# Matrix product plus bias, then tanh, by nested seven-product block multiplication

A Trainium2 kernel in Tile, and a series of changes to it. Each change is traced through the code, then its result is given.

The 4096 by 4096 output is cut into four column blocks of 1024 and sixteen row pairs of 256. Apart from the first three pairs of block 0, which `visit` and `down` multiply directly, each item of `items` is formed from the seven products `m1` to `m7`, and for the pairs listed in `partner` some products are split once more by `twice`. TensorE accumulates fp16 operands in eight PSUM banks, VectorE forms operand sums and block combinations, ScalarE copies banks and applies tanh, GpSimd issues the casting loads, and the sync queue moves most stores and the `scratch` traffic. A slot counter places the work: item n has its products at slot 7n plus the positions in `PRODUCTS`, and a slot runs its `work` list, then its products, then its `groups` entry. Under `tc.manual_schedule()` each engine follows this written order, while the framework adds the semaphores and gives tiles the slots of their tags.

## The reference

~~~python
import numpy as np
def setup_inputs():
    m, k, n = 4096, 4096, 4096
    return {
        "a": np.random.randn(m, k).astype(np.float32),
        "b": np.random.randn(k, n).astype(np.float32),
        "bias": np.random.randn(n).astype(np.float32),
    }
def reference(a: np.ndarray, b: np.ndarray, bias: np.ndarray) -> np.ndarray:
    return np.tanh(np.matmul(a, b) + bias)
import numpy as _np_drawn
_drawn = setup_inputs
def setup_inputs():
    _np_drawn.random.seed(43460892)
    return _drawn()
~~~

## The kernel

This version passes the check below.

~~~python
from contextlib import ExitStack
import concourse.bass as bass
import concourse.tile as tile
from concourse import mybir
from concourse._compat import with_exitstack
from concourse.bass import ds
P = 128
QP = 32
NB = 512
NCW = 2 * NB
T = 16
TB = 4
TP = T // 2
PLAIN = 3
WARM = 8
fp32 = mybir.dt.float32
fp16 = mybir.dt.float16
bf16 = mybir.dt.bfloat16
ADD = mybir.AluOpType.add
SUB = mybir.AluOpType.subtract
MUL = mybir.AluOpType.mult
TANH = mybir.ActivationFunctionType.Tanh
COPY = mybir.ActivationFunctionType.Copy
PRODUCTS = {
    0: ("m2", "s2", "b11"),
    2: ("m5", "s5", "b22"),
    4: ("m3", "a11", "d3"),
    5: ("m1", "s1", "d1"),
    6: ("m4", "a22", "d4"),
    8: ("m6", "s6", "e6"),
    10: ("m7", "s7", "e7"),
}
SLOTS = 7
LEAD = 3
FIRST = {0: 6, 2: 0, 4: 4, 5: 5, 6: 2, 8: 8, 10: 10}
LAST = (ds(0, 384), ds(384, 128))
TWICE = {2: ("m3",), 3: ("m3", "m4")}
TWO = {"m3": ("a11", "d3", "c", 0), "m4": ("a22", "d4", "d", 1)}
PLACE = {
    "m3": {"s2": 0, "s5": 1, "s1": 2, "s6": 3, "s7": 0},
    "m4": {"s2": 1, "s5": 2, "s1": 0, "s6": 3, "s7": 1},
}
HALF = (ds(0, NB // 2), ds(NB // 2, NB // 2))
QUADS = ("a11", "a12", "a21", "a22")
ORDER = "ABCCBAABCCBAABCCBAABCCBA"
ROWS = {"A": (0, 1), "B": (2, 3), "C": (4, 5)}
CTILES = (("e7_2", "e6_2"), ("e7_3", "e6_3"))
@with_exitstack
def kernel_body(
    ctx: ExitStack,
    tc: tile.TileContext,
    a: bass.AP,
    b: bass.AP,
    bias: bass.AP,
    out: bass.AP,
):
    nc = tc.nc
    M, K = a.shape
    K2, N = b.shape
    assert (M, K, K2, N) == (4096, 4096, 4096, 4096)
    NC = N // NCW
    NP = M // (2 * P)
    KQ = K // 4
    singles = ctx.enter_context(tc.tile_pool(name="singles", bufs=1))
    bops = ctx.enter_context(tc.tile_pool(name="bops", bufs=1))
    quads = ctx.enter_context(tc.tile_pool(name="quads", bufs=2))
    sums = ctx.enter_context(tc.tile_pool(name="sums", bufs=3))
    wide = ctx.enter_context(tc.tile_pool(name="wide", bufs=8))
    temps = ctx.enter_context(tc.tile_pool(name="temps", bufs=2))
    outs = ctx.enter_context(tc.tile_pool(name="outs", bufs=3))
    psum = ctx.enter_context(tc.tile_pool(name="psum", bufs=1, space=bass.MemoryType.PSUM))
    dram = ctx.enter_context(tc.tile_pool(name="dram", bufs=1, space=bass.MemoryType.DRAM))
    ctx.enter_context(tc.manual_schedule())
    def tt(out_, in0, in1, op):
        nc.vector.tensor_tensor(out=out_, in0=in0, in1=in1, op=op)
    zeros = singles.tile([P, NB], fp16, name="zeros")
    ident = singles.tile([P, P], fp16, name="ident")
    scratch = [dram.tile([P, 4, T, P], fp16, name=f"scratch_{i}") for i in range(NP)]
    def bank(n, s, what):
        two = items[n][2] is not None
        if what == "w":
            return banks[5 + 2 * (n % 2)]
        if what == "z":
            return banks[4 + 2 * (n % 2) + (s if two else 0)]
        return banks[(0 if what == "d" else 2) + (s if two else n % 2)]
    items = []
    for c in range(NC):
        order = list(range(NP)) if c % 2 == 0 else list(range(NP - 1, -1, -1))
        duo = tuple(order[:2])
        if c > 0:
            items += [(c, duo, 0, True), (c, duo, 1, True)]
        items += [(c, (i,), None, False) for i in order[2 if c else PLAIN:-2]]
        duo = tuple(reversed(order[-2:]))
        if c < NC - 1:
            items += [(c, duo, 0, False), (c, duo, 1, False)]
        else:
            items += [(c, (i,), None, False) for i in order[-2:]]
    early = {*range(5, NP - 2, 2), NP - 2, NP - 1}
    partner, twos = {}, {}
    for c in TWICE:
        alone = [n for n, item in enumerate(items) if item[0] == c and item[2] is None]
        partner.update(zip(alone[::2], alone[1::2]))
        twos.update({n: [i for i in TWICE[c] if i == "m3" or n > alone[1]] for n in alone})
    second = {v: k for k, v in partner.items()}
    def by_two(n, what):
        return what in twos.get(n, ())
    def again(n):
        return items[n][3]
    def stays(n):
        return n + 2 < len(items) and items[n + 2][3]
    def natural(n):
        c, pairs, part, _ = items[n]
        return not again(n) and (c == 0 or (c == 1 and pairs[0] not in early))
    def kept(n):
        c, pairs, part, _ = items[n]
        return natural(n) and (c == 1 or pairs[0] in early)
    nat, aset = {}, {}
    def load_nat(n, r):
        c, pairs, part, _ = items[n]
        for u in range(2):
            if n < LEAD:
                tl = wide.tile([P, 4, KQ // 2], fp16, name="nat", tag="wide")
                for q in (0, 2, 1, 3):
                    src = a[ds((2 * pairs[0] + r) * P, P), ds(q * KQ + u * KQ // 2, KQ // 2)]
                    nc.gpsimd.dma_start(
                        out=tl[ds(q * QP, QP), :, :],
                        in_=src.rearrange("(mb p) k -> p mb k", p=QP),
                    )
            elif part is None:
                tl = wide.tile([P, 2, KQ], fp16, name="nat", tag="wide")
                for q in (0, 2, 1, 3):
                    src = a[ds((2 * pairs[0] + r) * P + u * 2 * QP, 2 * QP), ds(q * KQ, KQ)]
                    nc.gpsimd.dma_start(
                        out=tl[ds(q * QP, QP), :, :],
                        in_=src.rearrange("(mb p) k -> p mb k", p=QP),
                    )
            else:
                tl = wide.tile([P, 4, KQ // 2], fp16, name="nat", tag="wide")
                for q in (0, 2, 1, 3):
                    src = a[ds((2 * pairs[u] + r) * P, P), ds(q * KQ + part * KQ // 2, KQ // 2)]
                    nc.gpsimd.dma_start(
                        out=tl[ds(q * QP, QP), :, :],
                        in_=src.rearrange("(mb p) k -> p mb k", p=QP),
                    )
            nat[n, r, u] = tl
    def quad(n, name):
        if name not in aset[n]:
            aset[n][name] = quads.tile([P, T, P], fp16, name=name, tag=name)
        return aset[n][name]
    def transpose(dst, src, lowest):
        nb, tb = src.shape[2], src.shape[3] // QP
        split = [(0, nb, "P mb b (t x) -> P mb b t x")]
        if lowest:
            split = [(0, 1, "P mb b (x t) -> P mb b t x"), (1, nb - 1, split[0][2])]
        for b0, n, order in split:
            if n:
                nc.vector.transpose(
                    dst[:, ds(b0 * tb, n * tb), :].rearrange(
                        "P (b t) (mb p) -> P mb b t p", t=tb, p=QP
                    ),
                    src[:, :, ds(b0, n), :].rearrange(order, t=tb),
                )
    def turn(n, name, u):
        c, pairs, part, _ = items[n]
        r, h = int(name[1]) - 1, int(name[2]) - 1
        src = nat[n, r, u].rearrange("P mb (b h k) -> P mb b h k", h=2, k=TB * QP)[:, :, :, h, :]
        if part is None and n >= LEAD:
            dst = quad(n, name)[:, :, ds(u * 2 * QP, 2 * QP)]
        else:
            dst = quad(n, name)[:, ds(u * TP, TP), :]
        transpose(dst, src, h == 0 and not part and not (u and n < LEAD))
    def stored(n, name):
        c, pairs, part, _ = items[n]
        i = QUADS.index(name)
        if part is None:
            return [(quad(n, name), scratch[pairs[0]][:, i, :, :])]
        return [
            (quad(n, name)[:, ds(s * TP, TP), :], scratch[p][:, i, ds(part * TP, TP), :])
            for s, p in enumerate(pairs)
        ]
    def keep(n, name):
        if kept(n):
            for here, there in stored(n, name):
                nc.sync.dma_start(out=there, in_=here)
    def fetch(n, name):
        for here, there in stored(n, name):
            nc.sync.dma_start(out=here, in_=there)
    def asum(n, name, half=None):
        s = aset[n]
        x, y = {
            "s2": ("a21", "a22"), "s5": ("a12", "a11"), "s1": ("a22", "a11"),
            "s6": ("a21", "a11"), "s7": ("a22", "a12"),
        }[name]
        over = {"s6": "a21", "s7": "a12"}.get(name)
        if half == 1:
            pass
        elif over is None or stays(n):
            s[name] = sums.tile([P, T, P], fp16, name=name, tag="sum")
        else:
            s[name] = s[over]
        ts_ = ds(0, T) if half is None else ds(half * TP, TP)
        tt(s[name][:, ts_], s[x][:, ts_], s[y][:, ts_], SUB)
    bop, raw = {}, {}
    side = bops.tile([P, TB, NCW], fp16, name="side", tag="side")
    def new_bop(name, blk):
        if blk == 0 and name in ("b11", "e6"):
            bop[name, blk] = side[:, :, ds(0 if name == "b11" else NB, NB)]
        else:
            bop[name, blk] = bops.tile([P, TB, NB], fp16, name=f"{name}_{blk}", tag=f"{name}_{blk}")
        return bop[name, blk]
    def load_b(dst, c, blk, h, j, nt=TB):
        off = b.offset + (2 * blk + h) * TB * QP * N + c * NCW + j * NB
        dx, dt = (1, QP) if h or blk else (TB, 1)
        for t in range(0, TB, nt):
            for q in (0, 2, 1, 3):
                src = bass.AP(
                    tensor=b.tensor, offset=off + (q * KQ + t * dt) * N,
                    ap=[[dx * N, QP], [dt * N, nt], [1, NB]],
                )
                nc.gpsimd.dma_start(out=dst[ds(q * QP, QP), ds(t, nt)], in_=src)
    def load_raw(name, c, blk):
        raw[name, blk] = wide.tile([P, TB, NB], fp16, name=name, tag="wide")
        nt = TB // 2 if c == 2 and name == "b21" else TB
        load_b(raw[name, blk], c, blk, *((0, 1) if name == "b12" else (1, 0)), nt)
    def load_op(name, c, blk):
        load_b(new_bop(name, blk), c, blk, *((0, 0) if name == "b11" else (1, 1)))
    def bsum(name, blk):
        x, y, op = {
            "d3": ("b12", "b22", ADD), "d1": ("b11", "b22", SUB), "d4": ("b11", "b21", ADD),
            "e6": ("b11", "b12", ADD), "e7": ("b21", "b22", ADD),
        }[name]
        x, y = (bop[i, blk] if (i, blk) in bop else raw[i, blk] for i in (x, y))
        tt(new_bop(name, blk), x, y, op)
    bias_bc = singles.tile([P, NCW], fp32, name="bias_bc")
    def load_bias(c):
        nb = NB if c == NC - 1 else NCW
        for n0 in range(0, NCW, nb):
            src = bias[ds(c * NCW + n0, nb)]
            nc.sync.dma_start(
                out=bias_bc[:, ds(n0, nb)],
                in_=bass.AP(tensor=src.tensor, offset=src.offset, ap=[[0, P], *src.ap]),
            )
    def bias_parts():
        x = bops.tile([2 * QP, 2, NB], fp32, name="x", tag="d1_1")
        parts = bops.tile([2 * QP, 3, NB], bf16, name="parts", tag="d4_1")
        pick = bops.tile([2 * QP, 2, P], bf16, name="pick", tag="e6_1")
        nc.vector.memset(zeros, 0.0)
        nc.vector.memset(ident, 1.0)
        nc.vector.memset(x[:, 0], 0.0)
        nc.sync.dma_start(out=x[::QP, 0], in_=bias[:NCW].rearrange("(j n) -> j n", n=NB))
        nc.vector.memset(pick, 0.0)
        for j in range(2):
            nc.vector.memset(pick[ds(j * QP, 1), j], 1.0)
        return x, parts, pick
    def split_bias(i, x, parts, pick):
        if i == 0:
            nc.vector.tensor_scalar(
                out=parts[:, 0], in0=x[:, 0], scalar1=3e38, scalar2=-3e38,
                op0=mybir.AluOpType.min, op1=mybir.AluOpType.max,
            )
            tt(x[:, 1], x[:, 0], parts[:, 0], SUB)
        else:
            nc.vector.tensor_copy(parts[:, 1], x[:, 1])
            tt(parts[:, 2], x[:, 1], parts[:, 1], SUB)
    def spread_bias(x, parts, pick):
        ps = [psum.tile([P, NB], fp32, name="spread", tag=f"ps_{4 + j}") for j in range(2)]
        for i in range(3):
            for j in range(2):
                nc.tensor.matmul(ps[j], pick[:, j], parts[:, i], start=i == 0, stop=i == 2)
        for j in range(2):
            nc.scalar.copy(bias_bc[:, ds(j * NB, NB)], ps[j])
    state, asides = {}, {}
    def last_product(n, left, right):
        c, (pair,), part, _ = items[n]
        st = state[n, 0]
        for to, half, queue in ((st["v"], LAST[0], nc.sync), (st["w"], LAST[1], nc.scalar)):
            for t in range(T):
                nc.tensor.matmul(
                    to[:, half], aset[n][left][:, t, :], bop[right, t // TB][:, t % TB, half],
                    start=False, stop=t == T - 1, skip_group_check=True,
                )
            o = new_out()
            nc.scalar.activation(o[:, half], to[:, half], TANH)
            queue.dma_start(
                out=out[ds((2 * pair + 1) * P, P), ds(c * NCW + NB + half.start, half.size)],
                in_=o[:, half],
            )
    def product(n, what, left, right):
        c, pairs, part, _ = items[n]
        for s, pair in enumerate(pairs):
            st = state.setdefault((n, s), {})
            where = {"m2": "z", "m5": "z", "m1": "z", "m7": "z", "m3": "c", "m4": "d", "m6": "v"}[what]
            if n < LEAD:
                where = {"m1": "w", "m7": "w"}.get(what, where)
            st[where] = bank(n, s, where)
            ts_ = range(T) if part is None else range(TP)
            for i, t in enumerate(ts_):
                at = aset[n][left][:, t + s * TP, :]
                tb = t if part is None else part * TP + t
                bt = bop[right, tb // TB][:, tb % TB, :]
                nc.tensor.matmul(
                    st[where], at, bt,
                    start=(what == "m2" or n < LEAD and what == "m1") and i == 0, stop=i == len(ts_) - 1,
                    skip_group_check=True,
                )
            if n < LEAD:
                lead_after(n, what, st)
            else:
                after(n, s, what, st)
    def store(o, pair, r, c, j):
        nc.sync.dma_start(
            out=out[ds((2 * pair + r) * P, P), ds(c * NCW + j * NB, NB)], in_=o
        )
    def new_out():
        return outs.tile([P, NB], fp32, name="o", tag="o")
    def result(src, *where):
        o = new_out()
        nc.scalar.activation(o, src, TANH)
        store(o, *where)
    def after(n, s, what, st):
        c, pairs, part, _ = items[n]
        pair = pairs[s]
        first, last = part in (None, 0), part in (None, 1)
        if what == "m2":
            add21 = bias_bc[:, :NB] if first else asides[pair][0]
            add12 = bias_bc[:, NB:] if first else asides[pair][1]
            st["d"] = bank(n, s, "d")
            if by_two(n, "m4"):
                st["ds"] = temps.tile([P, NB], fp32, name="ds", tag="ds")
                tt(st["ds"], st["z"], add21, ADD)
            else:
                tt(st["d"], st["z"], add21, ADD)
            st["s"] = temps.tile([P, NB], fp32, name="s", tag="sc")
            tt(st["s"], st["z"], add12, SUB)
        elif what == "m5":
            st["c"] = bank(n, s, "c")
            if by_two(n, "m3"):
                tt(st["s"], st["z"], st["s"], SUB)
                if n in second:
                    twice_after(n, "m3")
            else:
                tt(st["c"], st["z"], st["s"], SUB)
        elif what == "m3":
            if last:
                st["cs"] = temps.tile([P, NB], fp32, name="cs", tag="sc")
                nc.scalar.copy(st["cs"], st["c"])
                if not first:
                    tt(st["cs"], st["cs"], asides[pair][2], ADD)
                result(st["c"], pair, 0, c, 1)
            else:
                asides[pair] = [
                    tl[:, i]
                    for tl in (wide.tile([P, 2, NB], fp32, name="aside", tag="wide") for _ in range(2))
                    for i in range(2)
                ]
                nc.scalar.copy(asides[pair][1], st["c"])
        elif what == "m1":
            if last:
                st["v"] = bank(n, s, "v")
                if n in partner:
                    twice(n, "m3", 2)
                if n < len(items) - 1:
                    tt(st["v"], st["cs"], st["z"], SUB)
                else:
                    st["w"] = bank(n - 1, s, "z")
                    for to, half in ((st["v"], LAST[0]), (st["w"], LAST[1])):
                        tt(to[:, half], st["cs"][:, half], st["z"][:, half], SUB)
            else:
                st["v"] = bank(n, s, "v")
                nc.scalar.activation(st["v"], st["z"], COPY, scale=-1.0)
        elif what == "m4":
            if last:
                st["ds"] = temps.tile([P, NB], fp32, name="ds", tag="ds")
                nc.scalar.copy(st["ds"], st["d"])
                if not first:
                    tt(st["ds"], st["ds"], asides[pair][3], ADD)
                result(st["d"], pair, 1, c, 0)
            else:
                nc.scalar.copy(asides[pair][0], st["d"])
        elif what == "m6":
            if last:
                result(st["v"], pair, 1, c, 1)
            else:
                nc.scalar.copy(asides[pair][2], st["v"])
        else:
            if last:
                o = new_out()
                tt(o, st["ds"], st["z"], SUB)
                nc.scalar.activation(o, o, TANH)
                store(o, pair, 0, c, 0)
            else:
                nc.scalar.activation(asides[pair][3], st["z"], COPY, scale=-1.0)
    lefts, rights = [], {}
    def new_right(what, *names):
        for name in names:
            rights[what, name] = wide.tile([P, TP, NB // 2], fp16, name="g", tag="wide")
    def new_lefts():
        lefts[:] = [
            tl[:, ds(i * TP, TP)]
            for tl in (wide.tile([P, T, P], fp16, name="h", tag="wide") for _ in range(2))
            for i in range(2)
        ]
    def quarter(what, r, j, i):
        return bop[TWO[what][1], 2 * r + i][:, :, HALF[j]]
    def twice_right(what, name):
        x, y, op = {
            "d1": ((0, 0), (1, 1), SUB), "d4": ((0, 0), (1, 0), ADD), "d3": ((0, 1), (1, 1), ADD),
            "e6": ((0, 0), (0, 1), ADD), "e7": ((1, 0), (1, 1), ADD),
        }[name]
        over = {"e6": (0, 1), "e7": (1, 0)}.get(name)
        for i in range(2):
            if (what, name) in rights:
                to = rights[what, name][:, ds(i * TB, TB)]
            else:
                to = quarter(what, *over, i)
            tt(to, quarter(what, *x, i), quarter(what, *y, i), op)
    def twice_left(n, what, name):
        left = TWO[what][0]
        p, q = ([aset[i][left][:, ds(h * TP, TP)] for h in range(2)] for i in (n, partner[n]))
        x, y = {
            "s2": (q[0], q[1]), "s5": (p[1], p[0]), "s1": (q[1], p[0]),
            "s6": (q[0], p[0]), "s7": (p[1], q[1]),
        }[name]
        tt(lefts[PLACE[what][name]], x, y, SUB)
    def twice_clear(n, what):
        where = TWO[what][2]
        for i, j in ((n, 1), (partner[n], 0)):
            nc.scalar.copy(bank(i, 0, where)[:, HALF[j]], zeros[:, HALF[0]])
    def twice(n, what, group):
        left_, right_, where, wh = TWO[what]
        p, q = bank(n, 0, where), bank(partner[n], 0, where)
        w = banks[5 + 2 * (n % 2)][:, HALF[wh]]
        def one(to, left, right):
            over = {"e6": (0, 1), "e7": (1, 0)}.get(right, right)
            for t in range(TP):
                if isinstance(left, str):
                    at = lefts[PLACE[what][left]][:, t]
                else:
                    at = aset[left[0]][left_][:, left[1] * TP + t]
                if (what, right) in rights:
                    bt = rights[what, right][:, t]
                else:
                    bt = quarter(what, *over, t // TB)[:, t % TB]
                nc.tensor.matmul(
                    to, at, bt, start=False, stop=t == TP - 1, skip_group_check=True
                )
        if group == 0:
            one(q[:, HALF[0]], "s2", (0, 0))
            one(p[:, HALF[1]], "s5", (1, 1))
            x = new_out()[:, HALF[0]]
            nc.scalar.copy(x, q[:, HALF[0]])
            tt(w, x, p[:, HALF[1]], ADD)
        elif group == 1:
            one(w, "s1", "d1")
            one(q[:, HALF[0]], (partner[n], 1), "d4")
            one(p[:, HALF[1]], (n, 0), "d3")
            x = new_out()[:, HALF[0]]
            nc.scalar.copy(x, w)
            tt(p[:, HALF[0]], q[:, HALF[0]], x, SUB)
            tt(q[:, HALF[1]], p[:, HALF[1]], x, SUB)
        if group in (2, 3):
            one(p[:, HALF[0]], "s7", "e7")
        if group in (2, 4):
            one(q[:, HALF[1]], "s6", "e6")
        if group in (2, 3):
            twice_after(n, what)
        if group in (2, 4) and what == "m4":
            twice_after(partner[n], what)
    def twice_after(n, what):
        c, (pair,), part, _ = items[n]
        st = state[n, 0]
        if what == "m3":
            st["cs"] = temps.tile([P, NB], fp32, name="cs", tag="sc")
            tt(st["cs"], st["c"], st["s"], ADD)
            result(st["cs"], pair, 0, c, 1)
        else:
            tt(st["ds"], st["ds"], st["d"], ADD)
            result(st["ds"], pair, 1, c, 0)
    def lead_bias(n):
        nc.scalar.copy(bank(n, 0, "d"), bias_bc[:, :NB])
    def set_aside(st):
        st["zs"] = temps.tile([P, NB], fp32, name="zs", tag="sc")
        nc.scalar.copy(st["zs"], st["z"])
    def lead_add(n):
        c, (pair,), part, _ = items[n]
        st = state[n, 0]
        if n == 0:
            set_aside(st)
        tt(st["d"], st["d"], st["zs"], ADD)
        st["ds"] = temps.tile([P, NB], fp32, name="ds", tag="ds")
        nc.scalar.copy(st["ds"], st["d"])
    def lead_after(n, what, st):
        c, (pair,), part, _ = items[n]
        if what == "m2":
            st["c"] = bank(n, 0, "c")
            tt(st["c"], bias_bc[:, NB:], st["z"], SUB)
            if n:
                set_aside(st)
        elif what == "m3":
            st["cs"] = temps.tile([P, NB], fp32, name="cs", tag="sc")
            nc.scalar.copy(st["cs"], st["c"])
            result(st["d"], pair, 1, c, 0)
        elif what == "m1":
            st["v"] = st["c"]
            tt(st["v"], st["cs"], st["w"], SUB)
        elif what == "m5":
            o = new_out()
            tt(o, st["cs"], st["z"], ADD)
            nc.scalar.activation(o, o, TANH)
            store(o, pair, 0, c, 1)
            tt(st["ds"], st["ds"], st["z"], SUB)
        elif what == "m6":
            result(st["v"], pair, 1, c, 1)
        elif what == "m7":
            o = new_out()
            tt(o, st["ds"], st["w"], SUB)
            nc.scalar.activation(o, o, TANH)
            store(o, pair, 0, c, 0)
    work = {}
    def at_slot(slot, f, *args):
        work.setdefault(slot, []).append((f, args))
    def prepare(n):
        s0 = SLOTS * (n - 1)
        if again(n):
            at_slot(s0, lambda: aset[n].update((i, aset[n - 2][i]) for i in QUADS))
        elif natural(n):
            loads = {0: (-5, -4), 1: (4, 5), 2: (6, 7)}.get(n, (s0 - 7, s0 - 4))
            for r in (1, 0):
                at_slot(loads[1 - r], load_nat, n, r)
                if n == 1 and r:
                    at_slot(loads[0], store_ends, "A")
            turns = {
                0: (("a22", (-2, -1)), ("a21", (-2, -1)), ("a11", (3, 3)), ("a12", (3, 4))),
                1: (("a22", (5, 6)), ("a21", (5, 6)), ("a11", (8, 9)), ("a12", (8, 9))),
                2: (("a22", (10, 10)), ("a21", (12, 12)), ("a11", (14, 14)), ("a12", (15, 15))),
                3: (("a22", (15, 15)), ("a21", (17, 17)), ("a11", (18, 18)), ("a12", (19, 19))),
            }.get(n, [(i, (s0 + x, s0 + y)) for i, (x, y) in {
                "a22": (0, 0), "a21": (2, 2), "a11": (3, 4), "a12": (5, 5)
            }.items()])
            for name, at in turns:
                at_slot(at[0], turn, n, name, 0)
            for name, at in turns:
                at_slot(at[1], turn, n, name, 1)
                if n == 0 and name == "a22":
                    at_slot(-1, asum, n, "s2", 0)
                if n:
                    at_slot(at[1], keep, n, name)
        else:
            for name, at in (
                ("a21", 1), ("a11", -1 if n in second else 2),
                ("a22", 2 if n in partner and by_two(n, "m4") else 0), ("a12", 4),
            ):
                at_slot(s0 + at, fetch, n, name)
        late = stays(n)
        end_ = n == len(items) - 1
        sums_at = {"s2": 4, "s5": 6, "s1": 9}
        sums_at["s6"] = 12 if late else 13 if end_ else 8
        sums_at["s7"] = 15 if late else 12 if end_ else 13
        if n == 0:
            at_slot(-1, asum, n, "s2", 1)
            sums_at = {"s1": 10, "s5": 11, "s6": 12, "s7": 13}
        elif n == 1:
            sums_at = {"s2": 6, "s1": 9, "s5": 9, "s6": 13, "s7": 15}
        elif n == 2:
            sums_at = {"s2": 6, "s1": 8, "s5": 9, "s6": 12, "s7": 13}
        elif n == 3:
            sums_at["s2"] = 3
        elif n in partner and by_two(n, "m4"):
            sums_at["s2"] = 5
        for name, at in sums_at.items():
            at_slot(s0 + at, asum, n, name)
        if n < LEAD:
            at_slot(s0 + 11, lead_add, n)
            if n:
                at_slot(s0 + 4, lead_bias, n)
    def change(c, part, n):
        s0 = SLOTS * n
        blks = (2 * part, 2 * part + 1)
        for i, blk in enumerate(blks):
            at_slot(s0 + 1, load_op, "b11", c, blk)
            at_slot(s0 + 3, load_op, "b22", c, blk)
            at_slot(s0 + (4 if part else -3), load_raw, "b12", c, blk)
            at_slot(s0 + (8 if part else -2), load_raw, "b21", c, blk)
            s1 = s0 + 2 * part + i
            at_slot(s1 + 8, bsum, "d3", blk)
            at_slot(s1 + 9, bsum, "e6", blk)
            at_slot(s1 + 11, bsum, "d1", blk)
            at_slot(s1 + 12, bsum, "d4", blk)
            at_slot(s1 + 13, bsum, "e7", blk)
    mb = {}
    def opening_b(i, *js):
        for j in js or (0, 1):
            name = f"b{i % 2 + 1}{j + 1}"
            if i % 2 == j:
                load_op(name, 0, i // 2)
            else:
                load_raw(name, 0, i // 2)
    def right(kt, j):
        i, t = divmod(kt, TB)
        name = f"b{i % 2 + 1}{j + 1}"
        return (bop if i % 2 == j else raw)[name, i // 2][:, t, :]
    def down(m, j, k0, k1, fresh=False, stop=False):
        for kt in range(k0, k1):
            nc.tensor.matmul(
                mb[m % 4, j], aq[m, kt // T][:, kt % T, :], right(kt, j),
                start=fresh and kt == k0, stop=stop and kt == k1 - 1, skip_group_check=True,
            )
    aq = {}
    for h in range(2):
        for m in range(4):
            aq[m, h] = quads.tile([P, T, P], fp16, name=f"o{QUADS[m]}", tag=QUADS[m])
        for m in ROWS["C"]:
            aq[m, h] = bops.tile([P, T, P], fp16, name="ao", tag=CTILES[h][m - 4])
    rest = [(temps, "sc"), (temps, "ds"), (outs, "o"), (temps, "sc"), (temps, "ds"), (outs, "o"), (outs, "o")]
    taken = [0]
    def narrow(name):
        pool, tag = rest[taken[0] % len(rest)]
        taken[0] += 1
        return pool.tile([P, NB], fp32, name=name, tag=tag)
    spill = {}
    def put_aside(m, j):
        spill[m, j] = narrow("spill")
        nc.scalar.copy(spill[m, j], mb[m % 4, j])
    def bring_back(m, j):
        nc.scalar.copy(mb[m % 4, j], spill.pop((m, j)))
    def add_bias(m, aside):
        for j in range(2):
            to = spill[m, j] if aside else mb[m, j]
            tt(to, to, bias_bc[:, ds(j * NB, NB)], ADD)
    landed = {}
    def land(key, m, k0, nk, nrow=2):
        tl = sums.tile([P, 4 * nrow, nk * QP], fp16, name="land", tag="sum")
        for q in (0, 2, 1, 3):
            src = a[ds(m * P, nrow * P), ds(q * KQ + k0 * QP, nk * QP)]
            nc.gpsimd.dma_start(
                out=tl[ds(q * QP, QP)], in_=src.rearrange("(mb p) k -> p mb k", p=QP)
            )
        landed[key] = (tl, m, k0, nk)
    def turn_in(key, rows, k0=None, nk=None):
        tl, m0, l0, ln = landed[key]
        k0, nk = (l0, ln) if k0 is None else (k0, nk)
        for m in rows:
            src = tl[:, ds(4 * (m - m0), 4), ds((k0 - l0) * QP, nk * QP)]
            transpose(
                aq[m, k0 // T][:, ds(k0 % T, nk), :],
                src.rearrange("P mb (b k) -> P mb b k", k=min(nk, TB) * QP), k0 == 0,
            )
    def fill(n, w):
        ps = psum.tile([P, NB], fp32, name="warm", tag="ps_3")
        for i in range(n):
            nc.tensor.matmul(
                ps[:, ds(0, w)], zeros[:, :P], zeros[:, :w], start=i == 0, stop=i == n - 1
            )
    first = sums.tile([P, 4, 4, TB * QP], fp16, name="first", tag="sum")
    coarse = [bops.tile([P, 4, TB * QP], fp32, name="coarse", tag=t) for t in ("d3_1", "d3_2")]
    def load_first(m, queue, out_):
        src = a[ds(m * P, P), :].rearrange("p (q k) -> p q k", q=4)[:, :, ds(0, TB * QP)]
        queue.dma_start(out=out_, in_=src)
    load_first(0, nc.sync, coarse[0])
    load_first(1, nc.scalar, coarse[1])
    bias_tiles = bias_parts()
    fill(WARM, NB)
    load_first(2, nc.gpsimd, first[:, 2])
    nc.gpsimd.affine_select(
        out=ident, in_=ident, compare_op=mybir.AluOpType.is_equal, fill=0.0,
        base=0, pattern=[[-1, P]], channel_multiplier=1,
    )
    load_first(3, nc.gpsimd, first[:, 3])
    new_bop("b11", 0)
    raw["b12", 0] = side[:, :, ds(NB, NB)]
    for t in range(0, TB, 2):
        for q in (0, 2, 1, 3):
            src = bass.AP(
                tensor=b.tensor, offset=b.offset + (q * KQ + t) * N,
                ap=[[TB * N, QP], [N, 2], [1, NCW]],
            )
            nc.gpsimd.dma_start(out=side[ds(q * QP, QP), ds(t, 2), :], in_=src)
    land("C0", 4, 0, TP)
    opening_b(1)
    land("B1", 2, TB, TP)
    def turn_first(m, copy):
        if m < 2:
            copy(first[:, m], coarse[m])
        if m == 0:
            split_bias(0, *bias_tiles)
        tp = psum.tile([P, TB, P], fp16, name="tp", tag=f"ps_{4 + m}")
        for t in range(TB):
            nc.tensor.transpose(tp[:, t, :], first[:, m, :].rearrange("P q (x t) -> P t (q x)", t=TB)[:, t], ident)
        for t in range(0, TB, 2):
            copy(aq[m, 0][:, ds(t, 2), :], tp[:, ds(t, 2), :])
    turn_first(0, nc.vector.tensor_copy)
    fill(1, NB)
    turn_first(1, nc.scalar.copy)
    fill(3, NB)
    split_bias(1, *bias_tiles)
    turn_first(2, nc.vector.tensor_copy)
    fill(1, NB)
    turn_first(3, nc.scalar.copy)
    spread_bias(*bias_tiles)
    fill(2, NB)
    land("A1", 0, TB, TP)
    opening_b(2)
    for m in range(4):
        for j in range(2):
            mb[m, j] = psum.tile([P, NB], fp32, name=f"ps_{2 * m + j}", tag=f"ps_{2 * m + j}")
    banks = [mb[i] for i in ((3, 0), (0, 0), (2, 1), (1, 0), (2, 0), (0, 1), (3, 1), (1, 1))]
    ends = {}
    def end(m, j):
        if m in ROWS["C"]:
            if m not in ends:
                ends[m] = wide.tile([P, 2, NB], fp32, name="ends", tag="wide")
            o = ends[m][:, j]
        else:
            ends[m, j] = o = narrow("o") if m in ROWS["B"] or (m, j) == (0, 1) else new_out()
        nc.scalar.activation(o, mb[m % 4, j], TANH)
    def store_ends(g):
        for j in range(2):
            for m in reversed(ROWS[g]):
                nc.gpsimd.dma_start(
                    out=out[ds(m * P, P), ds(j * NB, NB)],
                    in_=ends[m][:, j] if g == "C" else ends[m, j],
                )
    def visit(v):
        g = ORDER[v]
        i = ORDER[:v].count(g)
        rows = ROWS[g]
        across = [(m, j) for j in range(2) for m in rows]
        if v == 0:
            for m in range(4):
                for j in range(2):
                    down(m, j, 0, 2, True)
        if i == 0 and g in "AB":
            for m, j in across:
                down(m, j, 2, TB, stop=True)
                if g == "A":
                    put_aside(m, j)
            return
        leaves = g != "B" and g != ORDER[v + 1]
        if i == 7:
            across = [(m, j) for j in range(2) for m in reversed(rows)]
        for m, j in across if v > 4 else [(m, j) for m in rows for j in range(2)]:
            down(m, j, TB * i, TB * (i + 1), i == 0, leaves or i == 7)
            if i == 7:
                end(m, j)
                if (m, j) == (3, 0):
                    lead_bias(0)
                if g == "B":
                    bring_back(*next(iter(spill)))
            elif leaves:
                put_aside(m, j)
            other = m + 4 if g == "A" else m - 4
            if leaves and i < 7 and (other, j) in spill:
                bring_back(other, j)
    def last_visit(j):
        for m in ROWS["A"]:
            down(m, j, 7 * TB, 8 * TB, stop=True)
            end(m, j)
    for slot, f, *args in (
        (-22, turn_in, "C0", (4, 5)),
        (-21, add_bias, 2, False), (-21, add_bias, 3, False),
        (-20, add_bias, 0, True), (-20, add_bias, 1, True),
        (-20, land, "C2", 4, TP, TP), (-20, opening_b, 3),
        (-19, turn_in, "B1", (2,), TB, 2), (-19, turn_in, "B1", (2,), TB + 2, 2),
        (-19, turn_in, "B1", (3,), TB, TB),
        (-18, turn_in, "A1", (0,), TB, 2), (-18, turn_in, "A1", (0,), TB + 2, 2),
        (-18, turn_in, "A1", (1,), TB, TB), (-18, turn_in, "A1", (0, 1), TP, TB),
        (-17, turn_in, "B1", (2, 3), TP, TB),
        (-17, land, "B3", 2, 3 * TB, TP), (-17, land, "A3", 0, 3 * TB, TP), (-17, opening_b, 4),
        (-17, add_bias, 4, True), (-17, add_bias, 5, True), (-17, bsum, "d4", 0),
        (-16, turn_in, "C2", (4, 5)),
        (-15, land, "C4", 4, T, TP), (-15, opening_b, 5),
        (-15, bsum, "d3", 0), (-15, bsum, "e6", 0), (-14, bsum, "d1", 0), (-14, bsum, "e7", 0),
        (-13, turn_in, "B3", (2, 3), 3 * TB, TB), (-13, turn_in, "B3", (2, 3), T, TB),
        (-13, turn_in, "A3", (0, 1), 3 * TB, TB), (-13, turn_in, "A3", (0, 1), T, TB),
        (-12, land, "B5", 2, 5 * TB, TP), (-12, land, "A5", 0, 5 * TB, TP), (-12, opening_b, 6),
        (-12, bsum, "d4", 1), (-12, bsum, "d3", 1), (-11, bsum, "e6", 1), (-11, bsum, "d1", 1),
        (-10, turn_in, "C4", (4, 5)), (-10, bsum, "e7", 1),
        (-9, land, "C6", 4, 6 * TB, TP), (-9, opening_b, 7),
        (-9, bsum, "d4", 2), (-8, bsum, "d3", 2), (-8, bsum, "e6", 2),
        (-7, turn_in, "B5", (2, 3)), (-7, turn_in, "A5", (0, 1)),
        (-6, land, "AB7", 0, 7 * TB, TB, 4),
        (-6, bsum, "d1", 2), (-6, bsum, "e7", 2),
        (-4, turn_in, "C6", (4, 5)),
        (-3, bsum, "d4", 3), (-3, bsum, "d3", 3), (-3, bsum, "d1", 3),
        (-2, turn_in, "AB7", (2, 3)),
        (0, turn_in, "AB7", (0, 1)), (0, bsum, "e6", 3), (1, bsum, "e7", 3),
        (0, store_ends, "B"), (7, store_ends, "C"),
    ):
        at_slot(slot, f, *args)
    for n in range(len(items)):
        aset[n] = {}
        prepare(n)
    for c in range(1, NC):
        n = next(n for n in range(len(items)) if items[n][0] == c)
        change(c, 0, n - 2)
        change(c, 1, n - 1)
        at_slot(SLOTS * (n - 1) + 3, load_bias, c)
    for c in TWICE:
        s0 = SLOTS * next(n for n in range(len(items)) if items[n][0] == c)
        at_slot(s0 + 10, rights.clear)
        extra = ("d1", "d4", "d3") if c == NC - 1 else ("d1", "d4", "d3", "e6")
        at_slot(s0 + 10, new_right, "m3", *extra)
        if c < NC - 1:
            at_slot(s0 + 14, new_right, "m3", "e7")
        for i, name in enumerate(("d1", "d4", "d3", "e6", "e7")):
            at_slot(s0 + 10 + i, twice_right, "m3", name)
        if "m4" in TWICE[c]:
            at_slot(s0 + 10, new_right, "m4", "d1")
            at_slot(s0 + 14, new_right, "m4", "d4", "d3")
            for at, name in ((15, "d1"), (16, "d4"), (17, "d3"), (28, "e6"), (29, "e7")):
                at_slot(s0 + at, twice_right, "m4", name)
        at_slot(s0 + 14, new_lefts)
    groups = {}
    for n in partner:
        s0 = SLOTS * n
        for name, at in (("s2", 1), ("s5", 1), ("s1", 2), ("s6", 3), ("s7", 4)):
            at_slot(s0 + at, twice_left, n, "m3", name)
        at_slot(s0 + 2, twice_clear, n, "m3")
        groups[s0 + 2] = (n, "m3", 0)
        groups[s0 + 4] = (n, "m3", 1)
        if by_two(n, "m4"):
            for name, at in (("s2", 4), ("s5", 5), ("s1", 6), ("s6", 6), ("s7", 8)):
                at_slot(s0 + at, twice_left, n, "m4", name)
            at_slot(s0 + 5, twice_clear, n, "m4")
            groups[s0 + 6] = (n, "m4", 0)
            groups[s0 + 7] = (n, "m4", 1)
            if partner[n] == len(items) - 1:
                groups[s0 + 8] = (n, "m4", 3)
                groups[s0 + 13] = (n, "m4", 4)
            else:
                groups[s0 + 8] = (n, "m4", 2)
    for slot in range(1 - len(ORDER), SLOTS * len(items) + 4):
        for f, args in work.get(slot, ()):
            f(*args)
        if slot < 0:
            visit(slot + len(ORDER) - 1)
        elif slot == 3:
            last_visit(0)
            last_visit(1)
        for pos, p in PRODUCTS.items():
            n, r = divmod(slot - pos, SLOTS)
            if r == 0 and 0 <= n < len(items):
                if n < LEAD:
                    product(n, *PRODUCTS[FIRST[pos]])
                elif p[0] in ("m3", "m4") and by_two(n, p[0]):
                    pass
                elif n < len(items) - 1 or p[0] not in ("m6", "m7"):
                    product(n, *p)
                elif p[0] == "m6":
                    product(n, *PRODUCTS[10])
                else:
                    last_product(n, *PRODUCTS[8][1:])
        if slot in groups:
            twice(*groups[slot])
_INS = ['a', 'b', 'bias']
_OUTS = [((4096, 4096), 'float32')]
def kernel(**inputs):
    import numpy as _np
    import concourse.bacc as _bacc
    import concourse.tile as _tile
    from concourse import mybir as _mybir
    from concourse.bass_utils import run_bass_kernel_spmd as _run
    nc = _bacc.Bacc("TRN2", target_bir_lowering=False, num_devices=1)
    arrays, args = {}, []
    for name in _INS:
        a = _np.ascontiguousarray(inputs[name])
        if a.dtype.kind in "iu":
            a = a.astype(_np.int64)
        arrays[f"in_{name}_dram"] = a
        args.append(nc.dram_tensor(f"in_{name}_dram", a.shape, _mybir.dt.from_np(a.dtype), kind="ExternalInput").ap())
    for i, (shape, dtype) in enumerate(_OUTS):
        dt = _mybir.dt.from_np(_np.dtype(dtype))
        args.append(nc.dram_tensor(f"out_{i}_dram", shape, dt, kind="ExternalOutput").ap())
    with _tile.TileContext(nc) as tc:
        kernel_body(tc, *args)
    r = _run(nc, [arrays], core_ids=[0])
    got = tuple(r.results[0][f"out_{i}_dram"] for i in range(len(_OUTS)))
    return got[0]
~~~

## The check

Each version is built for the chip and then run in the instruction-level simulator with its race detector on. The run must end, and the outputs must be finite and agree with the reference within bounds. A version can fail by a data race (a PSUM bank conflict among them), a semaphore race, a deadlock, NaN or inf, wrong values, a read of memory that it has not written, or a refusal by the build. The simulator fills memory that was never written with NaN and refuses most reads of bytes that still belong to an earlier tile. Tile gives a tile its slot at its first write; tiles of one tag take their slots in the order in which the code first writes them, while other ready work may be reordered; a deadlock over slots is found when the kernel is built.

## Change 1, to the kernel above

~~~diff
--- before.py
+++ after.py
@@ -96,14 +96,13 @@
         else:
             items += [(c, (i,), None, False) for i in order[-2:]]
     early = {*range(5, NP - 2, 2), NP - 2, NP - 1}
-    partner, twos = {}, {}
+    partner = {}
     for c in TWICE:
         alone = [n for n, item in enumerate(items) if item[0] == c and item[2] is None]
         partner.update(zip(alone[::2], alone[1::2]))
-        twos.update({n: [i for i in TWICE[c] if i == "m3" or n > alone[1]] for n in alone})
     second = {v: k for k, v in partner.items()}
     def by_two(n, what):
-        return what in twos.get(n, ())
+        return (n in partner or n in second) and what in TWICE[items[n][0]]
     def again(n):
         return items[n][3]
     def stays(n):
@@ -422,10 +421,6 @@
             "s6": (q[0], p[0]), "s7": (p[1], q[1]),
         }[name]
         tt(lefts[PLACE[what][name]], x, y, SUB)
-    def twice_clear(n, what):
-        where = TWO[what][2]
-        for i, j in ((n, 1), (partner[n], 0)):
-            nc.scalar.copy(bank(i, 0, where)[:, HALF[j]], zeros[:, HALF[0]])
     def twice(n, what, group):
         left_, right_, where, wh = TWO[what]
         p, q = bank(n, 0, where), bank(partner[n], 0, where)
@@ -445,6 +440,8 @@
                     to, at, bt, start=False, stop=t == TP - 1, skip_group_check=True
                 )
         if group == 0:
+            for to in (p[:, HALF[1]], q[:, HALF[0]]):
+                nc.scalar.copy(to, zeros[:, HALF[0]])
             one(q[:, HALF[0]], "s2", (0, 0))
             one(p[:, HALF[1]], "s5", (1, 1))
             x = new_out()[:, HALF[0]]
@@ -458,14 +455,12 @@
             nc.scalar.copy(x, w)
             tt(p[:, HALF[0]], q[:, HALF[0]], x, SUB)
             tt(q[:, HALF[1]], p[:, HALF[1]], x, SUB)
-        if group in (2, 3):
+        else:
             one(p[:, HALF[0]], "s7", "e7")
-        if group in (2, 4):
             one(q[:, HALF[1]], "s6", "e6")
-        if group in (2, 3):
             twice_after(n, what)
-        if group in (2, 4) and what == "m4":
-            twice_after(partner[n], what)
+            if what == "m4":
+                twice_after(partner[n], what)
     def twice_after(n, what):
         c, (pair,), part, _ = items[n]
         st = state[n, 0]
@@ -807,28 +802,22 @@
         if "m4" in TWICE[c]:
             at_slot(s0 + 10, new_right, "m4", "d1")
             at_slot(s0 + 14, new_right, "m4", "d4", "d3")
-            for at, name in ((15, "d1"), (16, "d4"), (17, "d3"), (28, "e6"), (29, "e7")):
-                at_slot(s0 + at, twice_right, "m4", name)
+            for i, name in enumerate(("d1", "d4", "d3", "e6", "e7")):
+                at_slot(s0 + 15 + i, twice_right, "m4", name)
         at_slot(s0 + 14, new_lefts)
     groups = {}
     for n in partner:
         s0 = SLOTS * n
         for name, at in (("s2", 1), ("s5", 1), ("s1", 2), ("s6", 3), ("s7", 4)):
             at_slot(s0 + at, twice_left, n, "m3", name)
-        at_slot(s0 + 2, twice_clear, n, "m3")
         groups[s0 + 2] = (n, "m3", 0)
         groups[s0 + 4] = (n, "m3", 1)
         if by_two(n, "m4"):
             for name, at in (("s2", 4), ("s5", 5), ("s1", 6), ("s6", 6), ("s7", 8)):
                 at_slot(s0 + at, twice_left, n, "m4", name)
-            at_slot(s0 + 5, twice_clear, n, "m4")
             groups[s0 + 6] = (n, "m4", 0)
             groups[s0 + 7] = (n, "m4", 1)
-            if partner[n] == len(items) - 1:
-                groups[s0 + 8] = (n, "m4", 3)
-                groups[s0 + 13] = (n, "m4", 4)
-            else:
-                groups[s0 + 8] = (n, "m4", 2)
+            groups[s0 + (13 if partner[n] == len(items) - 1 else 8)] = (n, "m4", 2)
     for slot in range(1 - len(ORDER), SLOTS * len(items) + 4):
         for f, args in work.get(slot, ()):
             f(*args)
~~~

The change widens `by_two` to every pair of a column block in `TWICE`, folds `twice_clear` into group 0, advances `m4`'s `e6`/`e7`, and merges the last pair's groups 3 and 4 at offset 13. Two things are to be checked: whether the first pair's early `ds` tile can get one of the two `ds` slots, and whether `m7` always reads `st["ds"]` after `twice_after` has added `st["d"]`.

Item 46 is part 1 of pairs (15, 14). Its `m4` at slot 7·46+6 = 328 creates a `ds` tile for `s` = 0 and another for `s` = 1, and each is last read by `tt(o, st["ds"], st["z"], SUB)` in `m7` at slot 332. Item 47 leads block 3's first pair, so `by_two(47, "m4")` is now true, and its `m2` at slot 329 first writes a third tile with `tt(st["ds"], st["z"], add21, ADD)`.

`temps` has `bufs=2`, and item 46 holds both slots. The add waits for one of them; a slot comes free only after a subtraction of slot 332; that subtraction stands behind the add in VectorE's written order, which `tc.manual_schedule()` keeps. Three tiles want two slots and the circle is closed, so the build cannot finish.

For pair (59, 60), group 2 now stands at slot 413+13 = 426, while item 59's `m7` reads `st["ds"]` at slot 423, before `twice_after` adds `st["d"]`. That second fault would give wrong values, but slots are settled at build time, so the deadlock is met first.

Verdict: it deadlocks.

Result: the version deadlocked.

~~~text
DeadlockException: Deadlock detected!
Tile ds_9420 (needed by I-9421, InstTensorTensor from kernel.py::75) is waiting for a slot of tag 'ds' (without tag= or offset=, a tile's tag is its name) of pool 'temps' (bufs=2); all of that tag's slots are held by ds_9376, ds_9390.
If the tiles on a line above must be live at the same time, raise bufs= for their tag or give some of them another tag.
  line 863, in kernel: with _tile.TileContext(nc) as tc:
~~~

## Change 2, to the kernel above

~~~diff
--- before.py
+++ after.py
@@ -422,10 +422,6 @@
             "s6": (q[0], p[0]), "s7": (p[1], q[1]),
         }[name]
         tt(lefts[PLACE[what][name]], x, y, SUB)
-    def twice_clear(n, what):
-        where = TWO[what][2]
-        for i, j in ((n, 1), (partner[n], 0)):
-            nc.scalar.copy(bank(i, 0, where)[:, HALF[j]], zeros[:, HALF[0]])
     def twice(n, what, group):
         left_, right_, where, wh = TWO[what]
         p, q = bank(n, 0, where), bank(partner[n], 0, where)
@@ -445,6 +441,8 @@
                     to, at, bt, start=False, stop=t == TP - 1, skip_group_check=True
                 )
         if group == 0:
+            for to in (p[:, HALF[1]], q[:, HALF[0]]):
+                nc.scalar.copy(to, zeros[:, HALF[0]])
             one(q[:, HALF[0]], "s2", (0, 0))
             one(p[:, HALF[1]], "s5", (1, 1))
             x = new_out()[:, HALF[0]]
@@ -458,14 +456,12 @@
             nc.scalar.copy(x, w)
             tt(p[:, HALF[0]], q[:, HALF[0]], x, SUB)
             tt(q[:, HALF[1]], p[:, HALF[1]], x, SUB)
-        if group in (2, 3):
+        else:
             one(p[:, HALF[0]], "s7", "e7")
-        if group in (2, 4):
             one(q[:, HALF[1]], "s6", "e6")
-        if group in (2, 3):
             twice_after(n, what)
-        if group in (2, 4) and what == "m4":
-            twice_after(partner[n], what)
+            if what == "m4":
+                twice_after(partner[n], what)
     def twice_after(n, what):
         c, (pair,), part, _ = items[n]
         st = state[n, 0]
@@ -815,13 +811,11 @@
         s0 = SLOTS * n
         for name, at in (("s2", 1), ("s5", 1), ("s1", 2), ("s6", 3), ("s7", 4)):
             at_slot(s0 + at, twice_left, n, "m3", name)
-        at_slot(s0 + 2, twice_clear, n, "m3")
         groups[s0 + 2] = (n, "m3", 0)
         groups[s0 + 4] = (n, "m3", 1)
         if by_two(n, "m4"):
             for name, at in (("s2", 4), ("s5", 5), ("s1", 6), ("s6", 6), ("s7", 8)):
                 at_slot(s0 + at, twice_left, n, "m4", name)
-            at_slot(s0 + 5, twice_clear, n, "m4")
             groups[s0 + 6] = (n, "m4", 0)
             groups[s0 + 7] = (n, "m4", 1)
             if partner[n] == len(items) - 1:
~~~

The change moves the zeroing of the half banks from `twice_clear` into group 0 of `twice`, and makes its final branch a plain `else`, leaving the `groups` table as it is. Two things are to be checked: whether each half bank's earlier contents are fully read before group 0 zeroes it, and whether every `s7` and `s6` product and every `twice_after` runs exactly once per pair.

Pair leads are odd, so for `m3` group 0 zeroes halves of `banks[3]` and `banks[2]` at slot 7n+2. The preceding item's `v` in those banks is read by `result(st["v"], pair, 1, c, 1)` at slot 7n+1. For `m4` the halves lie in `banks[1]` and `banks[0]` at slot 7n+6, and their last readers stand at slot 7n-6, or for n = 49 at slot 342 against 349. The earlier contents are consumed, so this place holds.

The `groups` table gives pair (59, 60) two closing entries: `(n, "m4", 3)` at slot 413+8 = 421 and `(n, "m4", 4)` at slot 426. Both now fall into the plain `else:`, so each runs `s7`, `s6` and both `twice_after` calls. At slot 426 the bank of item 60 receives the `s6` product a second time, and `tt(st["ds"], st["ds"], st["d"], ADD)` adds `st["d"]` to `ds` again.

Item 60's `m7` at slot 428 subtracts `st["z"]` from that `ds` and stores rows 0 to 127, columns 3072 to 3583. Those outputs are wrong, as are the `result(st["ds"], pair, 1, c, 0)` blocks stored again.

Verdict: it gives wrong values.

Result: the version gave wrong values.

~~~text
output 0 (4096, 4096): relative error 1.060e-01 (under 2e-2 is asked for); farthest at (0, 3079): -1.0 for 1.0
~~~

## Change 3, to the kernel above

~~~diff
--- before.py
+++ after.py
@@ -422,10 +422,6 @@
             "s6": (q[0], p[0]), "s7": (p[1], q[1]),
         }[name]
         tt(lefts[PLACE[what][name]], x, y, SUB)
-    def twice_clear(n, what):
-        where = TWO[what][2]
-        for i, j in ((n, 1), (partner[n], 0)):
-            nc.scalar.copy(bank(i, 0, where)[:, HALF[j]], zeros[:, HALF[0]])
     def twice(n, what, group):
         left_, right_, where, wh = TWO[what]
         p, q = bank(n, 0, where), bank(partner[n], 0, where)
@@ -445,6 +441,8 @@
                     to, at, bt, start=False, stop=t == TP - 1, skip_group_check=True
                 )
         if group == 0:
+            for to in (p[:, HALF[1]], q[:, HALF[0]]):
+                nc.scalar.copy(to, zeros[:, HALF[0]])
             one(q[:, HALF[0]], "s2", (0, 0))
             one(p[:, HALF[1]], "s5", (1, 1))
             x = new_out()[:, HALF[0]]
@@ -815,13 +813,11 @@
         s0 = SLOTS * n
         for name, at in (("s2", 1), ("s5", 1), ("s1", 2), ("s6", 3), ("s7", 4)):
             at_slot(s0 + at, twice_left, n, "m3", name)
-        at_slot(s0 + 2, twice_clear, n, "m3")
         groups[s0 + 2] = (n, "m3", 0)
         groups[s0 + 4] = (n, "m3", 1)
         if by_two(n, "m4"):
             for name, at in (("s2", 4), ("s5", 5), ("s1", 6), ("s6", 6), ("s7", 8)):
                 at_slot(s0 + at, twice_left, n, "m4", name)
-            at_slot(s0 + 5, twice_clear, n, "m4")
             groups[s0 + 6] = (n, "m4", 0)
             groups[s0 + 7] = (n, "m4", 1)
             if partner[n] == len(items) - 1:
~~~

The change removes `twice_clear` and its scheduled slots, and zeroes the same two half banks at the start of group 0 in `twice`. Two things are to be checked: whether the preceding item's `m6` result has been read from the shared `c`/`v` bank before the `m3` zeroing, and whether nothing between the old and new points relies on or writes the `m4` halves of the `d` banks.

A lead n is odd, so its `c` bank is `banks[3]` and its partner's is `banks[2]`; `v` uses the same two. Item n-1, including the two-pair items 30 and 46, has its `m6` and the reading activation `result(st["v"], pair, 1, c, 1)` at slot 7n+1. Group 0 runs at the end of slot 7n+2, on the same ScalarE queue. The only product in that slot is item n's `m5`, which touches `banks[6]` and `st["s"]`. The old `v` is read before the zeros land.

For `m4` the halves lie in `banks[1]` and `banks[0]`, and the copy moves from the start of slot 7n+5 to the end of 7n+6. Between stand `m1` and `twice(n, "m3", 2)`, which use `banks[6]`, `banks[3]` and `banks[2]`; plain `m4` is skipped there. The last readers of the `d` banks are at slot 7n-6, or for n = 49 item 48's `m4` at slot 342 against 349.

The copies still precede `one`. The Trainium skill's PSUM page says a zero seed is safe whether a matmul accumulates or overwrites.

Verdict: it passes the check.

Result: the version passed the check.

## Change 4, on top of change 3

~~~diff
--- before.py
+++ after.py
@@ -805,8 +805,8 @@
         if "m4" in TWICE[c]:
             at_slot(s0 + 10, new_right, "m4", "d1")
             at_slot(s0 + 14, new_right, "m4", "d4", "d3")
-            for at, name in ((15, "d1"), (16, "d4"), (17, "d3"), (28, "e6"), (29, "e7")):
-                at_slot(s0 + at, twice_right, "m4", name)
+            for i, name in enumerate(("d1", "d4", "d3", "e6", "e7")):
+                at_slot(s0 + 15 + i, twice_right, "m4", name)
         at_slot(s0 + 14, new_lefts)
     groups = {}
     for n in partner:
~~~

The change computes `m4`'s `e6` and `e7` right operands at offsets 18 and 19 instead of 28 and 29, directly after `d1`, `d4` and `d3`. Two things are to be checked: whether `twice_right` has read quarters (0, 1) and (1, 0) for `d3` and `d4` before they are overwritten, and whether every plain `m4` product has read the `d4` tiles in `bop` before `e6` and `e7` replace those quarters.

In block 3, `s0` is 7·45 = 315, so VectorE runs `d1`, `d4`, `d3`, `e6` and `e7` at slots 330, 331, 332, 333 and 334. `d4` reads quarters (0, 0) and (1, 0), `d3` reads (0, 1) and (1, 1), and both write their own `rights` tiles. `e6` overwrites (0, 1) and `e7` overwrites (1, 0) only afterwards, so `twice_right` has its inputs intact.

`new_right` makes no `m4` tile for `e6` or `e7`, so `to = quarter(what, *over, i)` writes into `bop` itself: columns 256 to 511 of `d4` blocks 0 and 1, and columns 0 to 255 of blocks 2 and 3. `twos` lists `m4` only for `n > alone[1]`, which is 48, so items 47 and 48 run plain `m4` through `product`, reading all four `d4` blocks at slots 335 and 342.

Both reads come after slot 334 and multiply `a22` by sums in place of `d4`. The error enters `st["d"]` and, through `st["ds"]`, `m7`. For item 48, pair 12, it reaches rows 3072 to 3327 of columns 3072 to 3583, and item 47's blocks are wrong likewise.

Verdict: it gives wrong values.

Result: the version gave wrong values.

~~~text
output 0 (4096, 4096): relative error 1.098e-01 (under 2e-2 is asked for); farthest at (3072, 3072): 1.0 for -1.0
~~~

## Change 5, on top of change 3

~~~diff
--- before.py
+++ after.py
@@ -34,7 +34,7 @@
 LEAD = 3
 FIRST = {0: 6, 2: 0, 4: 4, 5: 5, 6: 2, 8: 8, 10: 10}
 LAST = (ds(0, 384), ds(384, 128))
-TWICE = {2: ("m3",), 3: ("m3", "m4")}
+TWICE = {1: ("m3",), 2: ("m3",), 3: ("m3",)}
 TWO = {"m3": ("a11", "d3", "c", 0), "m4": ("a22", "d4", "d", 1)}
 PLACE = {
     "m3": {"s2": 0, "s5": 1, "s1": 2, "s6": 3, "s7": 0},
@@ -95,10 +95,14 @@
             items += [(c, duo, 0, False), (c, duo, 1, False)]
         else:
             items += [(c, (i,), None, False) for i in order[-2:]]
-    early = {*range(5, NP - 2, 2), NP - 2, NP - 1}
+    early = {*range(5, NP)}
     partner, twos = {}, {}
     for c in TWICE:
-        alone = [n for n, item in enumerate(items) if item[0] == c and item[2] is None]
+        alone = [
+            n for n, item in enumerate(items)
+            if item[0] == c and item[2] is None and (c > 1 or item[1][0] in early)
+        ]
+        alone = alone[: len(alone) // 2 * 2]
         partner.update(zip(alone[::2], alone[1::2]))
         twos.update({n: [i for i in TWICE[c] if i == "m3" or n > alone[1]] for n in alone})
     second = {v: k for k, v in partner.items()}
@@ -544,10 +548,7 @@
                 if n:
                     at_slot(at[1], keep, n, name)
         else:
-            for name, at in (
-                ("a21", 1), ("a11", -1 if n in second else 2),
-                ("a22", 2 if n in partner and by_two(n, "m4") else 0), ("a12", 4),
-            ):
+            for name, at in (("a22", 0), ("a21", 1), ("a11", -1 if n in second else 2), ("a12", 4)):
                 at_slot(s0 + at, fetch, n, name)
         late = stays(n)
         end_ = n == len(items) - 1
~~~

The change drops two-level `m4`, adds two-level `m3` for paired items of column block 1, and extends `early` so pairs 5 to 15 are stored in block 0 and fetched later. Two things are to be checked: whether the eight `wide` slots hold block 1's `rights` and `lefts` alongside `load_nat` and `asides` tiles, and whether `keep` writes each `scratch` tile before `fetch` reads it.

Block 1 starts at item 13, so `s0` is 91. Its last raw `b21` tile is read at slot 100, and the two second `aside` tiles of item 13 are last read by item 14's `m4` at slot 104. `rights` are first written at slots 101 to 105, five tiles in all, and the two `lefts` tiles at 106 and 107. Slot 104 has 2 + 4 = 6 live, and from 107 there are 7 of 8. The pairs are items 15 to 22, whose last group 2 is at slot 7·21+5 = 152. Items 15 to 23 are fetched and load nothing into `wide`; the next `load_nat`, for item 24, is at slot 154. The slots suffice. With `e6` and `e7` in tiles of their own, `d3` in `bop` stays whole for the plain `m3` of items 23 to 28.

Pairs 5 to 13 are items 2 to 10 of block 0, and each `keep` is listed after both `turn` halves, the last at slot 68. Items 11 and 12 keep pairs 15 and 14 by slot 82. The first fetch, item 15's `a22`, is at slot 98. The remaining pairs are kept as items 24 to 28 and fetched only in blocks 2 and 3. Each `scratch` tile is tracked, so every fetch waits for its stores.

Verdict: it passes the check.

Result: the version passed the check.
